# A change to a kernel

A Trainium2 kernel in raw Bass. Each change is traced through the code before it is run; then its result is given, and at the end why.

## The inputs

From the reference program:

~~~python
D_MODEL = 1024
BATCH = 1
SEQ = 256
DEPTH = 2
PLE_DIM = 256
GRID_W = 64
NA_HEADS = 8
NA_HEAD_DIM = 64
NA_ROWS = 8
NA_COLS = 16
NA_BAND = 2 * NA_COLS
NA_NCB = GRID_W // NA_COLS
NA_WIDTH = NA_HEADS * NA_HEAD_DIM
MLA_HEADS = 8
MLA_NOPE = 64
MLA_ROPE = 32
MLA_V = 64
MLA_Q_LORA = 768
MLA_KV_LORA = 256
MLA_WIDTH = MLA_HEADS * MLA_V
ROPE_THETA = 10000.0
Q_BLOCK = 128
N_IN = 3 * NA_WIDTH + MLA_Q_LORA + MLA_KV_LORA + MLA_ROPE + 2 * D_MODEL
D_FF = 2816
N_EXPERTS = 8
TOP_K = 2
D_FF_EXPERT = 3584
N_DENSE = (DEPTH + 1) // 2
N_MOE = DEPTH // 2
DEEPNORM_ALPHA = (2 * DEPTH) ** 0.25
DEEPNORM_BETA = (8 * DEPTH) ** -0.25
LN_EPS = 1e-5
RMS_EPS = 1e-6
MASK_VALUE = -1e30
DEPTH_2 = 1
HEAD_DIM = 64
N_HEADS_A = 4
N_HEADS_C = 4
N_HEADS_D = 4
CONV_CH = 4 * HEAD_DIM
CONV_K = 3
MIX_WIDTH = (N_HEADS_A + N_HEADS_C + N_HEADS_D) * HEAD_DIM + CONV_CH
N_GROUPS = MIX_WIDTH // HEAD_DIM
BLOCK = 128
CMP_LEN = 32
CMP_STRIDE = 16
CMP_HIDDEN = 256
SEL_BLOCK = 64
N_SELECT = 16
def setup_inputs(seed=0):
    out = dict(first_inputs(seed))
    for name, value in second_inputs(seed + 1).items():
        if name != "x":
            out[name + "_2"] = value
    return out
def setup_inputs(seed=0):
    import zlib
    import numpy as np
    out = dict(_drawn_inputs(seed))
    spreads = {}
    factors = {'b_gate': 8.0,
     'q_norm_g': 8.0,
     'w_uq': 2.714,
     'kv_norm_g': 8.0,
     'na_rpb': 8.0,
     'moe_b_router': 3.648,
     'b_gate_2': 8.0,
     'g_q_nsa_2': 8.0,
     'g_k_cmp_2': 8.0,
     'g_k_slc_2': 8.0,
     'g_k_win_2': 8.0,
     'pe_k_cmp_2': 7.783,
     'g_q_dil_2': 8.0,
     'g_k_dil_2': 8.0,
     'g_out_2': 3.729,
     'g_ffn_2': 4.663}
    for name, (base, spread) in spreads.items():
        noise = np.random.default_rng([zlib.crc32(name.encode()), seed]).standard_normal(out[name].shape)
        drawn = base * np.exp(spread * noise) if base else spread * noise
        out[name] = jnp.asarray(drawn.astype(out[name].dtype))
    for name, factor in factors.items():
        out[name] = (out[name] * factor).astype(out[name].dtype)
    return out
~~~

## The kernel

This version passes the check below. Parts that the changes do not touch are left out, as marked.

~~~python
from contextlib import ExitStack
import numpy as np
import concourse.bass as bass
from concourse import mybir
from concourse.alu_op_type import AluOpType as ALU
F32 = mybir.dt.float32
F32R = mybir.dt.float32r
I32 = mybir.dt.int32
U32 = mybir.dt.uint32
ACT = mybir.ActivationFunctionType
AX_X = mybir.AxisListType.X
P = 128
SEQ = 256
QT = SEQ // P
D = 1024
DT = D // P
# ... lines 17 to 61 left out
SLOTS, SLOT = 7, 4096
RING = SLOTS - 2
# ... lines 64 to 70 left out
    pairs, downs = f_tiles // 2, -(-f_tiles // 4)
# ... lines 72 to 93 left out
SHORTS = 6
# ... lines 95 to 117 left out
    out, at = {}, 0
# ... lines 119 to 176 left out
    put2("vis_cmp", dc >= 0)
    return c, c2
class Counts:
    def __init__(self):
        self.a = self.d = self.w = self.m = self.u = self.block = self.unit = self.pair = self.step = 0
def build(nc, t):
    with ExitStack() as ctx:
        base_of = {}
        def sb(name, shape, dt=F32):
            base_of[name] = -(-nc.sbuf_base // 32) * 32
            return ctx.enter_context(nc.sbuf_tensor(name, shape, dt))
        def parts(name, of, shape, first=0):
            return nc.alloc_sbuf_tensor_at(name, shape, F32R, offset=base_of[of] + 4 * first)
        def sem(name):
            return ctx.enter_context(nc.semaphore(name))
        ring = sb("weight_ring", [P, SLOTS, SLOT])
        x = sb("residual", [P, DT, SEQ])
        z = sb("pre_norm", [P, DT, SEQ])
        work = sb("work", [P, DT, SEQ])
        arena_gate = sb("arena_gate", [P, 4096])
        arena_mla = sb("arena_mla", [P, 4096])
        arena_o = sb("arena_o", [P, 2048])
        arena_bias = sb("arena_bias", [P, NA_H * BIAS_ROWS * GRID_W])
        probs = sb("probs", [P, 2, QT, SEQ])
        probsT = sb("probsT", [P, 2, QT, SEQ])
        std = sb("std", [P, 2, SEQ])
        tmp = sb("tmp", [P, 2, SEQ])
        small = sb("small", [P, 96])
        consts = sb("consts_sb", [P, CONST_N])
        params = sb("params_sb", [P, PARAM_N])
        idx = sb("expert_index", [P, QT, 8], U32)
        row_index = sb("expert_row", [P, 2 * QT], U32)
        overflow = sb("overflow", [P, 1], I32)
        def cut(arena, widths):
            out, at = [], 0
            for w in widths:
                out.append(arena[:, at:at + w])
                at += w
            assert at <= arena.shape[1]
            return out
        def tiles(ap, n):
            return ap.rearrange("p (t s) -> p t s", t=n)
        def const(name):
            return consts[:, slice(*CONST_AT[name])]
        def param(name):
            return params[:, slice(*PARAM_AT[name])]
        ring_lo = [parts(f"weights_rest{i}", "weight_ring", [P, SLOT], SLOT * i) for i in range(SLOTS)]
        q_na, k_na, v_na, v_mla = [tiles(a, n) for a, n in zip(cut(arena_gate, [1024] * 4), (4, 4, QT, QT))]
        ple_gates = [tiles(arena_mla[:, 2048 * l:2048 * (l + 1)], QT) for l in range(LAYERS)]
        embedded = [a[:, :, :, :].rearrange("p b t s -> p (b t s)") for a in (probs, probsT)]
        z_rows = z[:, :, :].rearrange("p t s -> p (t s)").rearrange("p (t d) -> p t d", t=QT)
        out_rows = x[:, :, :].rearrange("p t s -> p (t s)").rearrange("p (t d) -> p t d", t=QT)
        alpha_ident = std[:, 0, 0:P]
        row_stats, row_mean, row_log, row_root = cut(tmp[:, 1, 0:32], [24, 4, 2, 2])
        merged_parts = [parts("merged_short", "arena_mla", [P, DT, SEQ]), parts("merged_rest", "arena_mla", [P, DT, SEQ], 2048)]
        gates = [work, z]
        q_nope, q_rope, k_nope, k_rope = cut(arena_mla, [NOPE_TILES * SEQ, ROPE_TILES * SEQ, NOPE_TILES * SEQ, SEQ])
        q_nope, q_rope, k_nope = tiles(q_nope, NOPE_TILES), tiles(q_rope, ROPE_TILES), tiles(k_nope, NOPE_TILES)
        o_na, o_mla = [tiles(a, 4) for a in cut(arena_o, [1024, 1024])]
        na_bias = arena_bias[:, :].rearrange("p (h j c) -> p h j c", h=NA_H, j=BIAS_ROWS)
        lat, merged = work, work
        k_unturned = z[:, 0, :]
        in_x = [parts(name, "weight_ring", [P, DT, SEQ], SLOT * RING + 2048 * i) for i, name in enumerate(("layer_in_short", "layer_in_rest"))]
        lat_x = [parts("latents_short", "arena_o", [P, DT, SEQ]), parts("latents_rest", "probs", [P, DT, SEQ])]
        o_x = [parts("heads_short", "probs", [P, 4, SEQ]), parts("heads_rest", "probs", [P, 4, SEQ], 4 * SEQ)]
        in_w = [parts(f"layer_weights_short{b}", "weight_ring", [P, 2048], SLOT * (RING + 1) + 2048 * b) for b in range(2)]
        ff_silu = arena_mla[:, 2048:3072].rearrange("p (b s) -> p b s", b=2)
        assert base_of["arena_o"] == base_of["work"] + 5 * 4 * DT * SEQ
        ff_x_both = parts("ffn_in_both", "work", [P, 6, DT * SEQ])[:, 0:6:5, :]
        ff_up = std[:, :, :].rearrange("p t s -> p (t s)")
        ff_x = [tiles(ff_x_both[:, i, :], DT) for i in range(2)]
        ff_h = [parts("ffn_hidden_short", "arena_mla", [P, 4, 2, SEQ]), parts("ffn_hidden_rest", "probs", [P, 4, 2, SEQ])]
        assert base_of["probsT"] == base_of["probs"] + 4 * QT * 2 * SEQ
        ff_w = [parts(f"ffn_weights_short{b}", "arena_gate", [P, 2048], 2048 * (1 - b)) for b in range(2)]
        x_tok = arena_bias[:, 0:2048].rearrange("p (t d) -> p t d", t=QT)
        GROUP_W = 4 * CAP
        x_hi = parts("tokens_short", "arena_mla", [P, DT, CAP])
        x_lo = parts("tokens_rest", "arena_mla", [P, DT, CAP], DT * CAP)
        h_hi = parts("hidden_short", "arena_gate", [P, 2, 4, CAP])
        h_lo = parts("hidden_rest", "arena_gate", [P, 2, 4, CAP], 2 * GROUP_W)
        moe_h = arena_o[:, 0:GROUP_W]
        x_rows = arena_o[:, 512:512 + D]
        first_pick = arena_mla[:, 0:QT * CAP].rearrange("p (t c) -> p t c", t=QT)
        moe_y = arena_bias[:, 2048:2048 + D]
        shorts = [parts(f"expert_short{i}", of, [P, 2048], first) for i, (of, first) in enumerate(
            (("residual", 0), ("arena_gate", 2048), ("work", 0), ("arena_bias", 0), ("probs", 0), ("arena_mla", 2048)))]
        side_rows = nc.alloc_sbuf_tensor_at("side_rows", [P, D], F32, offset=base_of["std"])
        assert base_of["tmp"] == base_of["std"] + 4 * 2 * SEQ
        picked_rows = [x_rows, side_rows[:, :]]
        pick_gate, put_gate = arena_o[:, 1536:1792].rearrange("p (t c) -> p t c", t=QT), arena_o[:, 1792:2048]
        clear_rows = arena_mla[:, 3072:3072 + D]
        ROWS_E = PASSES * CAP
        ROWS_CLEAR = 16 * (2 * EXPERTS * PASSES - 1)
        rows_in = nc.dram_tensor("expert_rows_in", (EXPERTS * ROWS_E, D), F32, kind="Internal").ap()
        rows_out = nc.dram_tensor("expert_rows_out", (EXPERTS * ROWS_E, D), F32, kind="Internal").ap()
        pos, sel = [a.rearrange("p (t e) -> p t e", t=QT) for a in cut(arena_bias[:, 2048:2048 + 2 * QT * EXPERTS], [QT * EXPERTS] * 2)]
        const2 = {n: arena_bias[:, a:b] for n, (a, b) in CONST2_AT.items()}
        for n in ("dist", "dist_dil", "times_dil", "dist_cmp", "vis_cmp"):
            const2[n] = tiles(const2[n], QT)
        grp, qa, kk, cmp_in, hid_rows = cut(arena_gate, [2048, 512, 512, 512, CMP_HID])
        sq_stick = arena_gate[:, 3072:3072 + 2 * SEQ].rearrange("p (t s) -> p t s", t=2)
        grp, qa, kk, cmp_in = tiles(grp, DT), tiles(qa, 2), tiles(kk, 2), tiles(cmp_in, 2)
        qkd, qc, kc, vc, vd, cvb, cvc = cut(arena_mla, [1024, 512, 512, 512, 512, 512, 512])
        qkd = tiles(qkd, 4)
        qc, kc, vc, vd, cvb, cvc = [tiles(a, 2) for a in (qc, kc, vc, vd, cvb, cvc)]
        gu, vsw, win_k, win_v, hid, gate_l, gate_s, k_cmp, v_cmp, conv = cut(
            arena_o, [2 * (SEQ + 2), QT * VSW, 16 * N_CMP, 16 * N_CMP, 4 * N_CMP, 24, 24, N_CMP, HD, 512])
        tap = tmp[:, :, :]
        gu, vsw, conv = [tiles(a, 2) for a in (gu, vsw, conv)]
        vs, vw, gta = vsw[:, :, 0:HD], vsw[:, :, HD:2 * HD], vsw[:, :, 2 * HD:VSW]
        hid = tiles(hid, 4)
        hid_at = [slice(32 * i, 32 * i + N_CMP) for i in range(2)]
        lower, upper = slice(0, HD), slice(HD, P)
        win_k, win_v = [tiles(a, 16) for a in (win_k, win_v)]
        gate_l, gate_s = [a.rearrange("p (t c) -> p t c", t=QT) for a in (gate_l, gate_s)]
        gate_of = gate_s.rearrange("p t (h b) -> p t h b", h=A_H)
        STICK = sum(SEEN)
        stick_z, stick_work = [a[:, :, :].rearrange("p (h t) s -> p h (t s)", h=C_H)[:, :, 0:STICK] for a in (z, work)]
        after_first = slice(P, SEQ)
        sq_q, sq_kk, sq_qkd, sq_cmp = work[:, 0:2, :], work[:, 2, :], work[:, 4:8, :], tmp[:, 0, 0:N_CMP]
        GROUP_A, GROUP_CONV, GROUP_STICK, GROUP_D = range(4)
        GROUP_ORDER = (GROUP_CONV, GROUP_STICK, GROUP_D, GROUP_A)
        mix_x = [[parts(f"group{g}_short", "arena_mla", [P, 2, SEQ], at), parts(f"group{g}_rest", "arena_mla", [P, 2, SEQ], at + 512)]
                 for g, at in ((GROUP_A, 2048), (GROUP_CONV, 3072), (GROUP_STICK, 1024), (GROUP_D, 0))]
        sq_grp = {GROUP_A: probs[:, 0], GROUP_CONV: std[:, :, :], GROUP_STICK: sq_stick, GROUP_D: tmp[:, :, :]}
        silu_table = small[:, 16:17]
# ... lines 303 to 394 left out
        def pair_block(w1, w3, p1, p3):
            def dmas(slot):
                return [(tiles(slot[:, i * 2048:(i + 1) * 2048], DT), panel(w, p * 256, (p + 1) * 256))
                        for i, (w, p) in enumerate(((w1, p1), (w3, p3)))]
# ... lines 399 to 427 left out
        def ffn_units(f_tiles, n):
            a, d, w, units = n.a, n.d, n.w, []
            for i, (kind, g) in enumerate(ffn_order(f_tiles)):
# ... lines 431 to 456 left out
        def loads_of(plan):
            return sum(dmas is not None for dmas, _ in plan)
# ... lines 459 to 470 left out
        in2_at = offsets({i: width for i, width in enumerate(IN2_WIDTHS)})[0]
        first_in2 = loads_of(plan)
        for i, what in enumerate(("DDAAA", "AA", "AA", "AAAA", "AA", "AA")):
# ... lines 474 to 480 left out
        for at, (dmas, what) in enumerate(plan):
# ... lines 482 to 497 left out
        def in_units(l):
            units = []
            for i in range(IN_UNITS):
# ... lines 501 to 506 left out
                elif i == 4:
                    used = values_unit_used, l + 1
                elif i == 5:
# ... lines 510 to 519 left out
        mix_w_parts = [in_w[0][:, :], in_w[1][:, :], in_x[0][:, :, :].rearrange("p t s -> p (t s)")]
# ... lines 521 to 554 left out
        into = [dict(q=qa[rows(h), h // 2, :], out=grp[:, h // 2, :], at=rows(h), slope=SLOPES_A[h]) for h in range(A_H)]
# ... lines 556 to 574 left out
        def _(sp):
# ... lines 576 to 584 left out
            def load_experts(turn):
# ... lines 586 to 592 left out
                def rest(e):
# ... lines 594 to 596 left out
                with sp.Fori(0, EXPERTS - 1) as e:
                    rest(e)
# ... lines 599 to 601 left out
                rest(EXPERTS - 1)
            x_rows_of = t["x"].rearrange("(k p) s -> p k s", p=P)
            for i, (k0, k1) in enumerate(zip(FIRST_CUTS, FIRST_CUTS[1:])):
# ... lines 605 to 623 left out
            for i, (r, c0, c1) in enumerate(OUT_STEPS):
# ... lines 625 to 628 left out
        def _(pool):
            def load_bias(l):
                pool.dma_start(arena_bias[:, :], t["na_rpb"][l]).then_inc(bias_loaded, 16)
            def mask_bias(l):
                pool.wait_ge(bias_loaded, 16 * (l + 1))
                mask = const("na_mask").unsqueeze(1).to_broadcast([P, BIAS_ROWS, GRID_W])
# ... lines 635 to 698 left out
            steps = 0
            def step(ins):
                nonlocal steps
                steps += 1
                ins.then_inc(conv_step, 1)
                pool.wait_ge(conv_step, steps)
# ... lines 705 to 718 left out
        def _(pe):
# ... lines 720 to 768 left out
            def attention(first, pairs, fill, turns=None):
# ... lines 770 to 782 left out
                                m.then_inc(scores_ready, 1)
                    for i in range(QT):
                        tok = slice(i * P, (i + 1) * P)
                        for j, bank in zip(two, score_ps):
                            if j["rope"]:
                                q, k = j["rope"]
                                m = nc.tensor.matmul(bank[:, i * SEQ:(i + 1) * SEQ], q[:, tok], k, start=False, stop=True,
                                                     skip_group_check=True)
                                if i == QT - 1:
                                    m.then_inc(scores_ready, 1)
                def turn(a):
                    j = jobs[a]
                    pe.wait_ge(probs_ready, a + 1)
                    if turns is None and a >= 1:
                        pe.wait_ge(probsT_copied, a)
                    if turns is not None and a >= 2:
                        pe.wait_ge(probsT_copied, a - 1)
                    if turns is not None and a == 2 * first + 1:
                        pe.wait_ge(dve_tile_done, n.d)
                    bank = turns[a % 2] if turns else turn_ps
                    at = 0
                    for kt in range(len(j["v"])):
                        ks = min(P, j["keys"])
                        for i in range(kt if j["causal"] else 0, QT):
                            m = nc.tensor.transpose(bank[0:ks, at:at + P],
                                                    probs[:, a % 2, i, kt * P:kt * P + ks], const("ident"))
                            at += P
                    m.then_inc(probsT_ready, 1)
                def values(p):
                    two = jobs[2 * p:2 * p + 2]
                    pe.wait_ge(probsT_copied, 2 * p + 2)
                    if p >= 1:
                        pe.wait_ge(out_copied, p)
                    ks, tiles_k = min(P, two[0]["keys"]), len(two[0]["v"])
                    for i in range(tiles_k):
                        skip = i * P if two[0]["causal"] else 0
                        for b, j in enumerate(two):
                            m = nc.tensor.matmul(out_ps[j["at"], p % 2 * SEQ + skip:(p % 2 + 1) * SEQ], j["v"][i], probsT[0:ks, b, i, 0:SEQ - skip],
                                                 start=i == 0, stop=two[0]["causal"] or i == tiles_k - 1, skip_group_check=skip > 0)
                    m.then_inc(pv_ready, 1)
                for p in range(pairs + 2 if turns else 0):
                    if p < pairs:
                        scores(first + p)
                    if p >= 2:
                        values(first + p - 2)
                    if 1 <= p <= pairs:
                        turn(2 * (first + p) - 2)
                        turn(2 * (first + p) - 1)
                    if p <= pairs:
                        fill(p)
                for p in range(0 if turns else pairs + 1):
                    if p:
                        turn(2 * (first + p) - 2)
                    if p < pairs:
                        scores(first + p)
                    if p:
                        turn(2 * (first + p) - 1)
                    fill(p)
                    if p:
                        values(first + p - 1)
            def split_product(out, w, at, x_parts, first_k=0):
                short, rest = w
                steps = short.shape[1]
                for k in range(steps):
                    for i, (a, x_part) in enumerate(((short, 0), (short, 1), (rest, 0))):
                        m = nc.tensor.matmul(out, a[:, k, at], x_parts[x_part][:, first_k + k, :], start=(k == i == 0),
                                             stop=(k == steps - 1 and i == 2))
                return m
            def residual_rows(l):
                pe.wait_ge(alpha_ready, l + 1)
                for b in range(4):
                    turned_residual(b, alpha_ident)
            def turned_residual(b, ident):
                for j in range(4):
                    nc.tensor.matmul(acc_ps[b][:, j * P:(j + 1) * P], x[:, b % 2 * 4 + j, b // 2 * P:(b // 2 + 1) * P],
                                     ident, start=j == 0, stop=False, skip_group_check=True)
            def merged_rows(l, after):
                for u in range(4):
                    block, c, _ = layer_units(l)[u]
                    pe.wait_ge(*layer_unit_split(l, u))
                    short, rest = tiles(ff_w[u % 2][:, :], 4), tiles(ring_lo[block % RING][:, c * 2048:(c + 1) * 2048], 4)
                    for i in range(QT):
                        for k in range(4):
                            if u < 2 and i == 0:
                                pe.wait_ge(*after(4 * c + k))
                            for p, (a, w) in enumerate(((0, short), (1, short), (0, rest))):
                                m = nc.tensor.matmul(acc_ps[2 * i + u // 2][:, :], merged_parts[a][:, 4 * c + k, i * P:(i + 1) * P], w[:, k, :],
                                                     start=False, stop=(c == 1 and k == 3 and p == 2), skip_group_check=True)
                        if u == 3 and i == 0:
                            m.then_inc(acc_ready, 1)
                    m.then_inc(merged_unit_used, 1)
                n.block += 2
            def ple_rows(l, after, beside=None, between=None):
                for i in range(4, 8):
                    if between and i == 6:
                        between()
                    block, c, _ = layer_units(l)[i]
                    pe.wait_ge(*layer_unit_split(l, i))
                    short, rest = tiles(ff_w[i % 2][:, :], 4), tiles(ring_lo[block % RING][:, c * 2048:(c + 1) * 2048], 4)
                    if c == 0:
                        banks = [act_bank(), act_bank()]
                    for r, bank in enumerate(banks):
                        for k in range(4):
                            if i < 6 and r == 0:
                                pe.wait_ge(*after(4 * c + k))
                            for p, (a, w) in enumerate(((0, short), (1, short), (0, rest))):
                                m = nc.tensor.matmul(bank[:, :], ff_x[a][:, 4 * c + k, r * P:(r + 1) * P], w[:, k, :],
                                                     start=(c == k == p == 0), stop=(c == 1 and k == 3 and p == 2))
                        if c:
                            m.then_inc(act_tile_ready, 1)
                        if beside and i == 4:
                            beside[r]()
                    if c == 0:
                        m.then_inc(ple_unit_used, 1)
                n.block += 2
            def turn_x(banks, done):
                for i in range(QT):
                    for half in range(2):
                        bank = banks(2 * i + half)
                        for k in range(4):
                            m = nc.tensor.transpose(bank[:, k * P:(k + 1) * P], x[:, 4 * half + k, i * P:(i + 1) * P], const("ident"))
                        m.then_inc(done, 1)
            def half_terms(bank, w, at, k):
                short, rest = w
                both = ff_x_both[:, :, k * SEQ:(k + 1) * SEQ]
                if k:
                    nc.tensor.matmul(bank[:, 0:SEQ], rest[:, k, at], ff_x[0][:, k, :], start=False, stop=True, skip_group_check=True)
                m = nc.tensor.matmul(tiles(bank[:, :], 2), short[:, k, at], both, start=k == 0, stop=True,
                                     skip_group_check=k > 0)
                if k == 0:
                    nc.tensor.matmul(bank[:, 0:SEQ], rest[:, k, at], ff_x[0][:, k, :], start=False, stop=True, skip_group_check=True)
                return m
            def first_gate_tiles(w, after):
# ... lines 916 to 918 left out
                for k in range(DT):
                    pe.wait_ge(*after(k))
                    for j, bank in enumerate(banks):
# ... lines 922 to 924 left out
            def swiglu(f_tiles, after):
                units = ffn_units(f_tiles, n)
                for u, (kind, block, c, pair, _) in enumerate(units):
                    pe.wait_ge(ffn_w_split, n.unit + u + 1)
                    half = slice(c * 2048, (c + 1) * 2048)
                    short, rest = ff_w[u % 2][:, :], ring_lo[block % RING][:, half]
                    if kind == "w2":
                        pe.wait_ge(ffn_h_ready, n.pair + pair + 1)
                        short, rest = tiles(short, 2), tiles(rest, 2)
                        for b in range(4):
                            r, half = slice(b // 2 * P, (b // 2 + 1) * P), slice(b % 2 * 512, (b % 2 + 1) * 512)
                            for k in range(2):
                                for i, (w, h) in enumerate(((short, 0), (short, 1), (rest, 0))):
# ... lines 938 to 944 left out
                    else:
                        short, rest = tiles(short, DT), tiles(rest, DT)
                        if u == 0 and after:
                            first_gate_tiles((short, rest), after)
                            turned_residual(3, const("ident"))
                            continue
                        for j in range(2):
                            at = slice(j * P, (j + 1) * P)
                            bank = act_bank() if kind == "w1" else dve_bank()
                            for k in range(DT):
                                m = half_terms(bank, (short, rest), at, k)
# ... lines 956 to 959 left out
            def experts(turn):
# ... lines 961 to 966 left out
                def up(it, kind, g, c):
# ... lines 968 to 977 left out
                    short, rest = tiles(shorts[u % SHORTS][:, :], 4), tiles(ring_lo[slot][:, half], 4)
                    for k in range(4):
                        for i, (a, w) in enumerate(((x_hi, short), (x_hi, rest), (x_lo, short))):
# ... lines 981 to 989 left out
                def down(it, g, c):
# ... lines 991 to 997 left out
                    short, rest = tiles(shorts[u % SHORTS][:, :], 2), tiles(ring_lo[slot][:, half], 2)
                    for k in range(2):
                        for i, (h, w) in enumerate(((h_hi, short), (h_hi, rest), (h_lo, short))):
# ... lines 1001 to 1050 left out
                for columns in range(2):
                    done = 0
                    for c in range(2):
# ... lines 1054 to 1057 left out
                        short, rest = tiles(shorts[u % SHORTS][:, :], 2), tiles(ring_lo[slot][:, half], 2)
                        for k in range(2):
                            for i, (h, w) in enumerate(((h_hi, short), (h_hi, rest), (h_lo, short))):
# ... lines 1061 to 1071 left out
            def first_latents(w, xs):
# ... lines 1073 to 1077 left out
                for i, (k0, k1) in enumerate(zip(FIRST_CUTS, FIRST_CUTS[1:])):
# ... lines 1079 to 1095 left out
            for l in range(LAYERS):
                xs = k_tiles(x)
                for i, (c0, c1) in enumerate(lat_blocks(l)):
                    if l == i == 0:
                        first_latents(weights(DT, c1 - c0, landed=False), xs)
                    elif l == 0 or i == 0:
# ... lines 1102 to 1109 left out
                for i in range(-LAT_UNITS if l else 0, 0):
                    w = in_weights(i)
                    for j in range(2):
                        split_product(dve_bank()[:, 0:SEQ], w, slice(j * P, (j + 1) * P), in_x).then_inc(dve_tile_ready, 1)
                if l:
                    n.block += 2
                for i in range(4):
                    w = in_weights(i)
                    for j in range(2):
                        bank = act_bank() if i < 2 else dve_bank()
                        split_product(bank[:, 0:SEQ], w, slice(j * P, (j + 1) * P), in_x)\
# ... lines 1121 to 1130 left out
                for c in range(2):
                    short, rest = in_weights(4 + c)
                    for i in range(QT):
                        for k in range(DT):
                            for p, (w, x_part) in enumerate(((short, 0), (short, 1), (rest, 0))):
                                m = nc.tensor.matmul(banks[i][:, c * 256:(c + 1) * 256], in_x[x_part][:, k, i * P:(i + 1) * P],
# ... lines 1137 to 1154 left out
                for i in range(QT):
                    bank = act_bank()
                    for k in range(KVLT):
                        for p, (a, part) in enumerate(((w[0], 0), (w[0], 1), (w[1], 0))):
# ... lines 1159 to 1167 left out
                def beside_pair(p):
                    if p < layer_pairs:
                        w = in_weights(FIRST_GATE + p)
                        for j in range(2):
                            split_product(act_bank()[:, 0:SEQ], w, slice(j * P, (j + 1) * P), in_x).then_inc(act_tile_ready, 1)
# ... lines 1173 to 1179 left out
                assert layer_turn_ps[l][1] is dve_ps[(n.d + 1) % 2]
# ... lines 1181 to 1185 left out
                for j in range(DT):
                    bank, at = dve_bank(), slice(j * P, (j + 1) * P)
                    for k in range(4):
                        if j == 0 and k % 2 == 0:
                            pe.wait_ge(heads_w_split, 2 * l + k // 2 + 1)
                        short = tiles(in_w[k // 2][:, :], 2)[:, k % 2, at]
                        for i, (w, o) in enumerate(((short, 0), (short, 1), (heads_rest[:, k, at], 0))):
# ... lines 1193 to 1232 left out
                        nc.tensor.matmul(bank[:, 0:8], const("before"), sel[:, 0, 0:EXPERTS], start=True, stop=True)
# ... lines 1234 to 1283 left out
            def split_tiles(u):
                w, bank = in2_unit(u), act_bank()
                for j in range(2):
                    m = split_product(bank[:, j * SEQ:(j + 1) * SEQ], w, slice(j * P, (j + 1) * P), in_x)
                m.then_inc(act_tile_ready, 1)
            def split_rows(u):
                (short, rest), bank = in2_unit(u), act_bank()
                for i in range(QT):
                    for k in range(DT):
                        for p, (w, z_part) in enumerate(((short, 0), (short, 1), (rest, 0))):
                            m = nc.tensor.matmul(bank[:, i * SEQ:(i + 1) * SEQ], in_x[z_part][:, k, i * P:(i + 1) * P], w[:, k, :],
# ... lines 1295 to 1379 left out
            def split_mix(group, js, u):
# ... lines 1381 to 1384 left out
                short, rest = tiles(mix_w_parts[u], 4), tiles(ring_lo[block % RING][:, c * 2048:(c + 1) * 2048], 4)
                for j in js:
                    for i in range(2):
                        for p, (w, part) in enumerate(((short, 0), (short, 1), (rest, 0))):
# ... lines 1389 to 1394 left out
            def side(p):
# ... lines 1396 to 1398 left out
                elif p == 1:
# ... lines 1400 to 1403 left out
                elif p == 2:
                    split_tiles(4)
                    split_rows(5)
                elif p == 3:
                    for u in (6, 7, 8):
                        split_tiles(u)
                elif p == 4:
                    stick_scores()
                elif p == 5:
# ... lines 1413 to 1417 left out
                elif p == 6:
# ... lines 1419 to 1426 left out
                elif p == 7:
# ... lines 1428 to 1444 left out
        def _(act):
# ... lines 1446 to 1456 left out
            def logs_and_exps():
                nc.scalar.preload_act_table_set("natural_log_exp_and_others")
# ... lines 1459 to 1537 left out
            def experts(turn):
# ... lines 1539 to 1546 left out
                def one(it, e, last, first=False):
                    nc.scalar.activation(silu_table[:, 0:1], const("one"), ACT.Silu)
                    for u in range(UNITS):
# ... lines 1550 to 1559 left out
                        if u == UNITS - 1 and last:
                            logs_and_exps()
                            act.wait_ge(last_columns, turn + 1)
                        elif u == UNITS - 1:
# ... lines 1564 to 1568 left out
                        elif u == UNITS - 1:
# ... lines 1570 to 1576 left out
                        elif not last:
# ... lines 1578 to 1601 left out
            for i, (k0, k1) in enumerate(zip(FIRST_CUTS, FIRST_CUTS[1:-1])):
# ... lines 1603 to 1609 left out
            for l in range(LAYERS):
                logs_and_exps()
# ... lines 1612 to 1676 left out
                logs_and_exps()
# ... lines 1678 to 1730 left out
                if l == 0:
                    latent_short(1, -3)
                    latent_short(1, -2)
                    logs_and_exps()
# ... lines 1735 to 1737 left out
                        normed_x(l, 2, j, act_ps + job_ps[0:2])
                    else:
                        act.wait_ge(x_ready, DT * (2 * LAYERS - 1) + j + 1)
                        square(work[:, j, :], x[:, j, :], x_squared)
            def rooted(a, done):
                act.wait_ge(act_tile_done, n.a)
                nc.scalar.activation(a, a, ACT.Exp, scale=-0.5).then_inc(done, 1)
            def flat(a):
                return a.rearrange("p t s -> p (t s)")
            def mix_root():
                inverse_root_of_sum(std, 1.0 / D, "rms_eps", mix_root_ready)
            mix_root()
            def in2_short(u):
                block, c, _ = in2_units[u]
                act.wait_ge(*weights_landed(block))
                nc.scalar.activation(in_w[u % 2][:, :], ring[:, block % RING, c * 2048:(c + 1) * 2048], ACT.Copy)\
                    .then_inc(in2_act_short, 1)
            for u in range(2):
                in2_short(u)
            act.wait_ge(dve_tile_ready, d_tiles + 1)
            square(flat(sq_q), dve_ps[d_tiles % 2][:, :], head_squares_ready)
            act.wait_ge(dve_tile_ready, d_tiles + 2)
            square(sq_kk, dve_ps[(d_tiles + 1) % 2][:, 0:SEQ], head_squares_ready)
            inverse_root(flat(sq_q), width=512)
            rooted(sq_q, head_roots_ready)
            read(cmp_in[:, 0, :], ACT.Copy)
            inverse_root(sq_kk)
            rooted(sq_kk, head_roots_ready)
            read(flat(vsw), ACT.Copy, width=QT * VSW)
            act.wait_ge(gate_summed, 1)
            nc.scalar.activation(gate_s, gate_l, ACT.Exp, scale=-1.0).then_inc(gate_ready, 1)
            d_stick = d_tiles + 2
            def stick_logs(pair):
                act.wait_ge(dve_tile_done, d_stick + 2 * pair + 2)
                if pair == 0:
                    act.wait_ge(heads_normed, 1)
                at, to = [a[:, 2 * pair:2 * pair + 2, :] for a in (stick_z, stick_work)]
                nc.scalar.activation(to, at, ACT.Abs).then_inc(act_step, 1)
                act.wait_ge(act_step, 2 * pair + 1)
                nc.scalar.activation(to, to, ACT.Exp, scale=-1.0).then_inc(act_step, 1)
                act.wait_ge(act_step, 2 * pair + 2)
                nc.scalar.activation(to, to, ACT.Ln, bias=const("one")).then_inc(stick_log, 1)
            def stick_exp(pair):
                act.wait_ge(dve_tile_done, d_stick + 6 + 2 * pair)
                at = stick_z[:, 2 * pair:2 * pair + 2, :]
                nc.scalar.activation(at, at, ACT.Exp).then_inc(stick_attn, 1)
            def square_group(group):
                square(sq_grp[group], grp[:, 2 * group:2 * group + 2, :], group_squared)
            def mix_short(u):
                block, c = mix_units[u]
                act.wait_ge(*weights_landed(block))
                nc.scalar.activation(mix_w_parts[u], ring[:, block % RING, c * 2048:(c + 1) * 2048], ACT.Copy).then_inc(mix_w_short, 1)
            def root_group(group):
                inverse_root(flat(sq_grp[group]), width=512)
                rooted(sq_grp[group], group_roots_ready)
            def side(p):
                if p == 0:
                    read(flat(qkd[:, 0:2, :]), ACT.Copy, width=512)
                    in2_short(2)
                    read(flat(qkd[:, 2:4, :]), ACT.Copy, width=512)
                elif p == 1:
                    act.wait_ge(act_tile_done, n.a)
                    square(sq_qkd, qkd, head_squares_ready)
                    read(flat(vd), ACT.Copy, width=512)
                    in2_short(4)
                    inverse_root(flat(sq_qkd[:, 0:2, :]), width=512)
                    inverse_root(flat(sq_qkd[:, 2:4, :]), width=512)
                    rooted(sq_qkd, head_roots_ready)
                    read(flat(kc), ACT.Copy, width=512)
                elif p == 2:
                    read(flat(qc), ACT.Copy, width=512, scale=HD ** -0.5)
                    in2_short(6)
                    read(flat(vc), ACT.Copy, width=512)
                elif p == 3:
                    read(flat(cvc), ACT.Copy, width=512)
                    in2_short(8)
                    bank = ready()
                    nc.scalar.activation(gu[:, :, 2:2 + SEQ], tiles(bank[:, :], 2), ACT.Copy).then_inc(act_tile_done, 1)
                    read(flat(cvb), ACT.Copy, width=512)
                elif p == 4:
                    stick_logs(0)
                    stick_logs(1)
                    for at in hid_at:
                        read(hid_rows[at, :], ACT.Gelu_apprx_tanh, rows=at)
                    logs_and_exps()
                elif p == 5:
                    for i in range(2):
                        read(flat(hid[:, 2 * i:2 * i + 2, :]), ACT.Copy, width=2 * N_CMP)
                    stick_exp(0)
                    bank = ready()
                    nc.scalar.activation(k_cmp, bank[:, 0:N_CMP], ACT.Copy)
                    nc.scalar.activation(v_cmp[0:N_CMP, :], bank[0:N_CMP, HD:2 * HD], ACT.Copy).then_inc(act_tile_done, 1)
                    act.wait_ge(act_tile_done, n.a)
                    act.wait_ge(conv_done, 1)
                    square(sq_cmp, k_cmp, head_squares_ready)
                    inverse_root(sq_cmp, width=N_CMP)
                    rooted(sq_cmp, head_roots_ready)
                    square_group(GROUP_CONV)
                elif p == 6:
                    act.wait_ge(dve_tile_done, d_stick + 9)
                    square_group(GROUP_STICK)
                    mix_short(0)
                    mix_short(1)
                    root_group(GROUP_STICK)
                elif p == 7:
                    act.wait_ge(out_copied, LAYERS * layer_pairs + 6)
                    square_group(GROUP_D)
                    root_group(GROUP_D)
            def amid_copies(p, copied):
                if p == 6 and copied == 0:
                    stick_exp(1)
                elif p == 6:
                    root_group(GROUP_CONV)
            attention(LAYERS * layer_pairs, hybrid_pairs, side, amid_copies)
            act.wait_ge(out_copied, LAYERS * layer_pairs + hybrid_pairs)
            square_group(GROUP_A)
            mix_short(2)
            first_block = ffn_first[1]
            def ffn_short(u):
                act.wait_ge(*weights_landed(first_block))
                nc.scalar.activation(ff_w[u][:, :], ring[:, first_block % RING, u * 2048:(u + 1) * 2048], ACT.Copy).then_inc(ffn_w_short, 1)
            ffn_short(0)
            root_group(GROUP_A)
            act.wait_ge(group_normed, DT)
            ffn_short(1)
            for i, (j0, j1) in enumerate(LAST_STEPS):
                act.wait_ge(x_mixed, i + 1)
                square(z[:, j0:j1, :], x[:, j0:j1, :], x_mixed_squared)
            mix_root()
            for j in range(DT):
                act.wait_ge(rms_ready, DT + j + 1)
                nc.scalar.activation(ff_x[0][:, j, :], z[:, j, :], ACT.Copy).then_inc(ffn_x_short, 1)
            at = Counts()
            at.a, at.d, at.w, at.block = n.a, total.d - FFT2, total.w - FFT2 // 2, first_block
            swiglu(ffn_units(FFT2, at))
            assert n.a == total.a
        @block.vector
        def _(dve):
            n = Counts()
            V = nc.vector
            V.memset(work[:, 0, :], 0.0).then_inc(busy_cleared, 1)
            def ready():
                i = n.d
                n.d += 1
                dve.wait_ge(dve_tile_ready, i + 1)
                return dve_ps[i % 2]
            def step(ins):
                n.step += 1
                ins.then_inc(dve_step, 1)
                dve.wait_ge(dve_step, n.step)
            def copy(out, rows=slice(0, P), width=SEQ):
                V.tensor_copy(out, ready()[rows, 0:width]).then_inc(dve_tile_done, 1)
            def row_part(b):
                return z_rows[:, b // 2, b % 2 * 512:(b % 2 + 1) * 512]
            def row_spread_of(b, src):
                m = V.bn_stats(row_stats[:, 6 * b:6 * b + 6], src)
                if b % 2:
                    step(m)
                    V.bn_aggr(row_mean[:, b - 1:b + 1], row_stats[:, 6 * b - 6:6 * b + 6]).then_inc(row_spread, 1)
            def rows_normalised(norm, i, src):
                dve.wait_ge(row_roots, QT * norm + i + 1)
                for b in (2 * i, 2 * i + 1):
                    V.tensor_scalar(row_part(b), src(b), row_mean[:, 2 * i:2 * i + 1], row_root[:, i:i + 1], ALU.subtract, ALU.mult)\
                        .then_inc(rows_normed[i], 1)
            def second_norm(l, summed, order=range(4)):
                for i, b in enumerate(order):
                    dve.wait_ge(*summed(i))
                    V.tensor_tensor(row_part(b), row_part(b), acc_ps[b][:, :], ALU.add).then_inc(z_ready, 1)
                    dve.wait_ge(z_ready, 4 * l + i + 1)
                    row_spread_of(b, row_part(b))
                for i in range(QT):
                    rows_normalised(2 * l + 1, i, row_part)
            def first_norm(l):
# ... lines 1911 to 1945 left out
            def attention(first, pairs, between=None, fill=None, ahead=None, lag=1):
                def maxima(a):
# ... lines 1948 to 1956 left out
                    if j["vis"] is not None:
# ... lines 1958 to 1964 left out
                    elif j["kind"] == "na":
# ... lines 1966 to 1976 left out
                def normalise(a):
# ... lines 1978 to 1980 left out
                    if j["times"] is not None:
# ... lines 1982 to 1987 left out
                    if j["gate"] is not None:
                        step(V.tensor_tensor(rinv[:, b, :], rinv[:, b, :], j["gate"], ALU.mult))
                    for i in range(QT):
                        p = probs[:, b, i, 0:width_of(j, i)]
                        if j["vis"] is not None:
# ... lines 1993 to 2082 left out
            def swiglu(units):
                w_first = [sem_value for kind, _, _, pair, (_, sem_value) in units if kind == "w2" and pair == 0][0]
                for u, (kind, _, _, pair, _) in enumerate(units):
# ... lines 2086 to 2092 left out
                    elif kind == "w3":
# ... lines 2094 to 2103 left out
                    if kind == "w3":
                        if pair >= 4:
                            dve.wait_ge(down_used, w_first + pair - 4)
                        short, rest = [a[:, pair % 4].rearrange("p f s -> p (f s)") for a in ff_h]
                        dve.wait_ge(ffn_h_full, n.pair)
                        V.tensor_copy(short, h).then_inc(ffn_h_short, 1)
                        dve.wait_ge(ffn_h_short, n.pair)
                        V.tensor_tensor(rest, h, short, ALU.subtract).then_inc(ffn_h_ready, 1)
# ... lines 2112 to 2116 left out
            def router():
                V.tensor_copy(expert_logits, ready()[0:EXPERTS, 0:SEQ]).then_inc(dve_tile_done, 1)
                bank = ready()
                V.tensor_tensor(logits, tiles(bank[:, 0:16], QT),
                                param("router_b").unsqueeze(1).to_broadcast([P, QT, 8]), ALU.add).then_inc(dve_tile_done, 1)
# ... lines 2122 to 2163 left out
            def experts(turn):
# ... lines 2165 to 2191 left out
                def one(it, last, rests=ALL_RESTS):
                    for u in range(UNITS):
# ... lines 2194 to 2203 left out
                        for ahead in range(rests[u], rests[u + 1]):
                            if ahead < UNITS:
                                expert_rest(it, ahead)
                            elif not last:
# ... lines 2208 to 2217 left out
            for l in range(LAYERS):
                if l:
                    for j in range(DT + 1):
                        if j < DT:
                            dve.wait_ge(x_ready, DT * (2 * l - 1) + j + 1)
                            V.tensor_copy(in_x[0][:, j, :], x[:, j, :]).then_inc(in_x_short, 1)
                        if j >= 1:
                            dve.wait_ge(in_x_short, 1 + j)
                            V.tensor_tensor(in_x[1][:, j - 1, :], x[:, j - 1, :], in_x[0][:, j - 1, :], ALU.subtract)\
# ... lines 2227 to 2229 left out
                for j in range(QLT + KVLT):
                    copy(lat[:, j, :])
                    if l:
                        if j in (0, 3):
                            latent_rest(l, -2 if j == 0 else -1)
                        elif j in (5, 7):
                            split_in_w(l, 0 if j == 5 else 1)
                    elif j == 1:
                        for here in x_here:
                            dve.wait_ge(here, 16)
                        V.tensor_copy(in_x[0][:, :, :], x[:, :, :]).then_inc(in_x_short, 1)
                    elif j == 3:
                        dve.wait_ge(in_x_short, 1)
                        V.tensor_tensor(in_x[1][:, :, :], x[:, :, :], in_x[0][:, :, :], ALU.subtract).then_inc(in_x_split, 1)
                    elif j in (5, 6):
# ... lines 2245 to 2273 left out
                cos, sin = [const(name).unsqueeze(1).to_broadcast([P, ROPE_TILES, SEQ]) for name in ("cos", "sin")]
# ... lines 2275 to 2359 left out
                else:
# ... lines 2361 to 2365 left out
                    for b in range(4):
# ... lines 2367 to 2373 left out
                        elif b > 1:
# ... lines 2375 to 2379 left out
                else:
# ... lines 2381 to 2383 left out
                    with dve.If(more > 0):
                        for turn in range(1, PASSES):
                            dve.wait_ge(y_summed, QT * turn)
                            for i, b in enumerate(PUT_ORDER):
# ... lines 2388 to 2413 left out
            V.tensor_copy(in_x[0][:, :, :], z[:, :, :]).then_inc(in2_x_short, 1)
            dve.wait_ge(in2_x_short, 1)
            V.tensor_tensor(in_x[1][:, :, :], z[:, :, :], in_x[0][:, :, :], ALU.subtract).then_inc(in2_x_split, 1)
# ... lines 2417 to 2442 left out
            V.tensor_tensor(gate_l, gta, param("b_gate_2").unsqueeze(1).to_broadcast([P, QT, 12]), ALU.add)\
                .then_inc(gate_summed, 1)
            def windows():
                dve.wait_ge(cmp_swapped, 32)
                for of_v, win, pe_name in ((0, win_k, "pe_k"), (1, win_v, "pe_v")):
                    for half, r in enumerate((lower, upper)):
                        src = cmp_in[:, (half + of_v) % 2, :]
                        for part in range(2):
                            a = src[r, part * 16:part * 16 + 16 * N_CMP].rearrange("p (n s) -> p s n", s=16)[:, half::2, :]
                            e = param(pe_name)[r, part * 8:part * 8 + 8].unsqueeze(2).to_broadcast([HD, 8, N_CMP])
# ... lines 2453 to 2474 left out
            def split_group(i, group):
                short, rest = mix_x[group]
                normed = work[:, 2 * group:2 * group + 2, :]
                dve.wait_ge(group_normed, 2 * (i + 1))
                V.tensor_copy(short[:, :, :], normed).then_inc(mix_x_short, 1)
                dve.wait_ge(mix_x_short, i + 1)
                V.tensor_tensor(rest[:, :, :], normed, short[:, :, :], ALU.subtract).then_inc(mix_x_split, 1)
            def between(p):
# ... lines 2483 to 2486 left out
                elif p == 4:
# ... lines 2488 to 2490 left out
                elif p == 5:
                    stick_left(0)
                elif p == 6:
# ... lines 2494 to 2498 left out
            def side(p):
# ... lines 2500 to 2502 left out
                elif p == 1:
# ... lines 2504 to 2506 left out
                elif p == 2:
# ... lines 2508 to 2513 left out
                elif p == 3:
                    in2_rest(8)
                elif p == 4:
                    stick_soft_of(0)
                    stick_soft_of(1)
                elif p == 5:
# ... lines 2520 to 2522 left out
                elif p == 6:
                    split_group(0, GROUP_CONV)
                    mix_rest(0)
                elif p == 7:
# ... lines 2527 to 2539 left out
            for i, (j0, j1) in enumerate(LAST_STEPS):
# ... lines 2541 to 2560 left out
            for i, (r, c0, c1) in enumerate(OUT_STEPS):
# ... lines 2562 to 2565 left out
def lay_out(inputs):
# ... lines 2567 to 2569 left out
    def twice(v):
# ... lines 2571 to 2574 left out
    parts = {
# ... lines 2576 to 2580 left out
        "g_q_nsa": twice(f["g_q_nsa_2"][0]), "g_k_cmp": twice(f["g_k_cmp_2"][0]), "g_k_direct": np.concatenate([f["g_k_slc_2"][0], f["g_k_win_2"][0]]).reshape(P, 1), "g_q_dil": twice(f["g_q_dil_2"][0]), "g_k_dil": twice(f["g_k_dil_2"][0]),
# ... lines 2582 to 2584 left out
    arrays = {"x": f["x"][0].T, "p": f["p"][:, 0].transpose(0, 2, 1), "consts": c, "consts2": c2,
              "params": np.concatenate([parts[n] for n in PARAM_W], axis=1)}
# ... lines 2587 to 2622 left out
~~~

## The check

Each version is built for the chip and then run in the instruction-level simulator with its race detector on. The run must end, and the outputs must be finite and agree with the reference within bounds. A version can fail by a data race, a semaphore race, a deadlock, NaN or inf, wrong values, a read of memory that it has not written, or a refusal by the build. The simulator fills memory that was never written with NaN and refuses most reads of bytes that still belong to an earlier tile.

## Change 1, to the kernel above

~~~diff
--- before.py
+++ after.py
@@ -237,6 +237,7 @@
         lat, merged = work, work
         k_unturned = z[:, 0, :]
         in_x = [parts(name, "weight_ring", [P, DT, SEQ], SLOT * RING + 2048 * i) for i, name in enumerate(("layer_in_short", "layer_in_rest"))]
+        in_x_both = parts("layer_in_both", "weight_ring", [P, 2, DT * SEQ], SLOT * RING)
         lat_x = [parts("latents_short", "arena_o", [P, DT, SEQ]), parts("latents_rest", "probs", [P, DT, SEQ])]
         o_x = [parts("heads_short", "probs", [P, 4, SEQ]), parts("heads_rest", "probs", [P, 4, SEQ], 4 * SEQ)]
         in_w = [parts(f"layer_weights_short{b}", "weight_ring", [P, 2048], SLOT * (RING + 1) + 2048 * b) for b in range(2)]
@@ -843,6 +844,15 @@
             def split_product(out, w, at, x_parts, first_k=0):
                 short, rest = w
                 steps = short.shape[1]
+                if x_parts is in_x:
+                    twice = out.unsqueeze(1).to_broadcast([P, 2, SEQ])
+                    for i, (a, x_part) in enumerate(((short, 0), (short, 1), (rest, 0))):
+                        nc.tensor.matmul(out, a[:, 0, at], in_x[x_part][:, 0, :], start=i == 0, stop=False)
+                    for k in range(1, steps):
+                        nc.tensor.matmul(out, rest[:, k, at], in_x[0][:, k, :], start=False, stop=False)
+                        m = nc.tensor.matmul(twice, short[:, k, at], in_x_both[:, :, k * SEQ:(k + 1) * SEQ], start=False,
+                                             stop=k == steps - 1)
+                    return m
                 for k in range(steps):
                     for i, (a, x_part) in enumerate(((short, 0), (short, 1), (rest, 0))):
                         m = nc.tensor.matmul(out, a[:, k, at], x_parts[x_part][:, first_k + k, :], start=(k == i == 0),
~~~

### Trace

1. The diff has two hunks.
 - Hunk one adds `in_x_both`, an F32R view `[P, 2, DT * SEQ]` at `weight_ring` + `SLOT * RING`. It adds no space, semaphore or tag.
 - Hunk two adds a branch to `split_product`, taken when `x_parts is in_x`. At k=0 it issues three matmuls. For k from 1 it issues one `rest` matmul of 256 columns and one `short` matmul of 512 columns, whose output `twice` names the same 256 PSUM columns twice. It returns the last `m`.

2. Does `in_x_both` cover exactly the two parts? `parts` adds 4 * first bytes to the base. `in_x[i]` starts at element 4096*5 + 2048*i, so at 20480 and 22528. `in_x_both` starts at 20480 with rows of 2048, so row 0 is `layer_in_short` and row 1 is `layer_in_rest`. Within a row, `k * SEQ:(k + 1) * SEQ` equals `[:, k, :]` of a `[DT, SEQ]` tile. For k=1 that is 256:512; for k=7 it is 1792:2048. The end, 24576, is the end of slot 5. The view is exact.

3. Who writes those bytes before the read? At layer 0, `V.tensor_copy(in_x[0][:, :, :], x[:, :, :]).then_inc(in_x_short, 1)` is followed by `V.tensor_tensor(in_x[1]...).then_inc(in_x_split, 1)`. At l=1 the parts are written tile by tile, and the second half from `z` ends with `in2_x_split`. The old order (short, 0), (short, 1), (rest, 0) at k=0 read both parts already, and the new k=0 triple keeps that order. The old code put no wait inside the loop, so every k had to be ready at the call, or be covered by a wait in the caller. The callers' waits at 1102-1109 and inside `in_weights` are left out, but none sat between k steps. The new code reads no byte earlier than the old one could within that call.

4. Are the terms complete? Old, per k: short*x0, short*x1, rest*x0. New, for k≥1: rest*x0 from the single matmul, and short*(x0, x1) from the double one. For k=1, `short[:, 1, at]` meets both x rows; the middle trip k=4 reads 1024:1280 of each; the last, k=7, has `stop=True`. The count is 3 + 7*2 = 17 instructions against 24. `first_k` is dropped: the printed calls with `in_x` use its default 0.

5. Do shapes fit? The printed callers give `bank[:, 0:SEQ]` or `bank[:, j * SEQ:(j + 1) * SEQ]`, both `[P, 256]`, with `at` of 128 columns. The moving operand is 512 elements, the limit stated for all dtypes. `half_terms` has the same short-by-both operand form, with an F32 output. The output stays within 1 KiB of a single bank.

6. Does a later `start` spoil an earlier sum? In `split_tiles`, j=0 finishes before j=1 opens, and the Trainium skill's PSUM page says `first_mm` clears bits, not data. The j=0 values stay. The double matmuls carry `start=False`, so no clear falls between the two passes.

7. Does naming each PSUM element twice in one matmul add both products? The PSUM page of the Trainium skill gives the rule for flags 0: where the bit is set, each output element accumulates. The k=0 matmul with `start=i == 0` set the bits of all 256 columns, so columns 0-255 of the stream add short*x0 and columns 256-511 add short*x1 onto the same addresses. The TensorE page describes columns entering one per cycle, so the two visits lie 256 columns apart. With the double form at k=0 under `start`, the second visit could overwrite the first; the branch avoids that. The skill does not say that a repeated output address is refused, nor states outright that it is summed. If the whole output were gathered, added and scattered at once, the x0 product for k≥1 would vanish and values would be plainly wrong. This stays the open risk.

8. Consumers and counts: each caller attaches its increment to the returned `m`, which is the last matmul issued, and the TensorE page says MATMULs complete in program order. So `act_tile_ready` and `dve_tile_ready` still follow all writes. The increment count is unchanged. The FFN's `half_terms` is untouched.

9. Weighing: addresses, term count, bits and signalling all close on printed lines. The riskiest new access is the `twice` output. The line that closes it best is the k=0 triple with `start=i == 0, stop=False`, which sets every bit before accumulation. The remaining doubt is a lost repeated add (F), then a refusal of the step-0 output (H). The forecast is a narrow pass.

Verdict before the run: it passes the check (chance of passing: 52 in 100).

### Result

The version was refused by the build.

~~~text
AssertionError: Matmult output 0 (act_ps0): the access pattern [[512, 128], [0, 2], [1, 256]] ([step, count] pairs, steps in elements) names some elements more than once. No semaphore wait can go between two writes of one instruction, and bass does not define which of them stays (an accumulating DMA loses additions). Name each element once, or split the instruction into several, each waiting for the one before to complete.
  line 2630, in kernel: build(nc, t)
  line 719, in build: @block.tensor
  line 1130, in _: split_product(bank[:, 0:SEQ], w, slice(j * P, (j + 1) * P), in_x)\
  line 853, in split_product: m = nc.tensor.matmul(twice, short[:, k, at], in_x_both[:, :, k * SEQ:(k + 1) * SEQ], start=False,
~~~

## Why change 1 failed

Another version passed the same check. Against the failing version (the hunks that bear on the fault; 3 others are left out):

~~~diff
--- before.py
+++ after.py
@@ -237,7 +237,6 @@
         lat, merged = work, work
         k_unturned = z[:, 0, :]
         in_x = [parts(name, "weight_ring", [P, DT, SEQ], SLOT * RING + 2048 * i) for i, name in enumerate(("layer_in_short", "layer_in_rest"))]
-        in_x_both = parts("layer_in_both", "weight_ring", [P, 2, DT * SEQ], SLOT * RING)
         lat_x = [parts("latents_short", "arena_o", [P, DT, SEQ]), parts("latents_rest", "probs", [P, DT, SEQ])]
         o_x = [parts("heads_short", "probs", [P, 4, SEQ]), parts("heads_rest", "probs", [P, 4, SEQ], 4 * SEQ)]
         in_w = [parts(f"layer_weights_short{b}", "weight_ring", [P, 2048], SLOT * (RING + 1) + 2048 * b) for b in range(2)]
@@ -844,15 +843,6 @@
             def split_product(out, w, at, x_parts, first_k=0):
                 short, rest = w
                 steps = short.shape[1]
-                if x_parts is in_x:
-                    twice = out.unsqueeze(1).to_broadcast([P, 2, SEQ])
-                    for i, (a, x_part) in enumerate(((short, 0), (short, 1), (rest, 0))):
-                        nc.tensor.matmul(out, a[:, 0, at], in_x[x_part][:, 0, :], start=i == 0, stop=False)
-                    for k in range(1, steps):
-                        nc.tensor.matmul(out, rest[:, k, at], in_x[0][:, k, :], start=False, stop=False)
-                        m = nc.tensor.matmul(twice, short[:, k, at], in_x_both[:, :, k * SEQ:(k + 1) * SEQ], start=False,
-                                             stop=k == steps - 1)
-                    return m
                 for k in range(steps):
                     for i, (a, x_part) in enumerate(((short, 0), (short, 1), (rest, 0))):
                         m = nc.tensor.matmul(out, a[:, k, at], x_parts[x_part][:, first_k + k, :], start=(k == i == 0),
~~~

The cause is `twice = out.unsqueeze(1).to_broadcast([P, 2, SEQ])`, used as the output of `nc.tensor.matmul(twice, short[:, k, at], in_x_both[...], ...)`. It gives the output a dimension of step 0 and count 2, so each of 256 PSUM columns is named twice by one instruction. The message prints this pattern: `[[512, 128], [0, 2], [1, 256]]` on `act_ps0`.

The refusal comes at the first use with `in_x`. For layer 0 the loop `range(-LAT_UNITS if l else 0, 0)` is empty, so the printed loop `for i in range(4)` with `bank = act_bank() if i < 2` reaches the branch. The three matmuls of k=0 and the `rest` matmul of k=1 have ordinary outputs; the k=1 `twice` matmul stops the build.

The rule comes from the message: an output access pattern must name each element once, because no semaphore wait can go between two writes of one instruction. The DMA page has a like rule for DMA destinations.

Hunk 2 removes the branch and restores three matmuls per k, each with 256 distinct output columns. Hunk 1 only drops the unused view. This cures the fault: the repeated output is gone.

On a chip. The build refuses this version, so no program exists and nothing reaches a chip.

The trace in hindsight. Step 7 met the cause and left it open: "The skill does not say that a repeated output address is refused, nor states outright that it is summed." It argued from columns entering one per cycle that two visits 256 columns apart add. Step 9 then named the k=0 triple as the line that "closes it best". Setting bits beforehand does not touch the repeated naming, so nothing was closed.

Step 5 compared the new matmul with `half_terms`, but only in its operand form. There the output is `tiles(bank[:, :], 2)`, 512 distinct columns; here the step-0 dimension made the output itself the new thing. The DMA page's warning about a destination with a step of 0 and a count above 1 was the nearest hint and was not weighed. Step 9 ranked the refusal behind wrong values.

The count of 17 against 24 matmuls and the addresses of step 2 hold.

To carry over. When a change broadcasts or unsqueezes a matmul's output to fold two products into one instruction, write out its step and count pairs: a step of 0 with a count above 1 is refused at build, here with `start=False` on the matmul.
